# A change to a kernel

A Trainium2 kernel in raw Bass. Each change is traced through the code before it is run; then its result is given, and at the end why.

## The inputs

From the reference program:

~~~python
D_MODEL = 1024
BATCH = 1
SEQ = 512
DEPTH = 2
DEC_BATCH = 8
DEC_SEQ = 4
PAST_LEN = 4096
PAGE_SIZE = 128
HG_HEADS = 4
HG_DK = 128
HG_DV = 128
GLA_HEADS = 4
GLA_DK = 64
GLA_DV = 128
GLA_RANK = 16
GLA_GATE_NORM = 16.0
ML_HEADS = 4
ML_DK = 128
ML_DV = 128
N_BRANCH = 3
BRANCH_W = 512
D_FF = 2816
CHUNK = 64
EPS = 1e-6
NEG_BIG = -1e30
_SPLIT_SIZES = (
    HG_HEADS * HG_DK, HG_HEADS * HG_DK, HG_HEADS * HG_DV, HG_HEADS * HG_DV,
    GLA_HEADS * GLA_DK, GLA_HEADS * GLA_DK, GLA_HEADS * GLA_DV, GLA_HEADS * GLA_DV,
    GLA_RANK,
    ML_HEADS * ML_DK, ML_HEADS * ML_DK, ML_HEADS * ML_DV, ML_HEADS * ML_DV,
    ML_HEADS, ML_HEADS,
    N_BRANCH * D_MODEL,
)
D_IN = int(sum(_SPLIT_SIZES))
_SPLIT_IDX = [int(v) for v in np.cumsum(_SPLIT_SIZES)[:-1]]
kernel_name = "hybrid_hgrn2_gla_mlstm_macaron_step"
_drawn_inputs = setup_inputs
def setup_inputs(seed: int = 0) -> dict:
    key = jax.random.key(seed)
    ks = jax.random.split(key, 32)
    nrm = lambda k, shape, scale: jax.random.normal(k, shape, jnp.float32) * scale
    gain = lambda k, shape: 1.0 + nrm(k, shape, 0.02)
    hd = (DEPTH, DEC_BATCH)
    return {
        "x_prompt": nrm(ks[0], (BATCH, SEQ, D_MODEL), 1.0),
        "x_sample": nrm(ks[1], (DEC_BATCH, DEC_SEQ, D_MODEL), 1.0),
        "state_hgrn": nrm(ks[2], hd + (HG_HEADS, HG_DK, HG_DV), 0.5),
        "state_gla": nrm(ks[3], hd + (GLA_HEADS, GLA_DK, GLA_DV), 1.0),
        "state_mlstm_C": nrm(ks[4], hd + (ML_HEADS, ML_DK, ML_DV), 0.5),
        "state_mlstm_n": nrm(ks[5], hd + (ML_HEADS, ML_DK), 0.5),
        "state_mlstm_m": nrm(ks[6], hd + (ML_HEADS,), 1.0),
        "ffn1_norm": gain(ks[7], (DEPTH, D_MODEL)),
        "ffn1_w_up": nrm(ks[8], (DEPTH, D_MODEL, 2 * D_FF), D_MODEL ** -0.5),
        "ffn1_w_down": nrm(ks[9], (DEPTH, D_FF, D_MODEL), D_FF ** -0.5),
        "mix_norm": gain(ks[10], (DEPTH, D_MODEL)),
        "w_in": nrm(ks[11], (DEPTH, D_MODEL, D_IN), D_MODEL ** -0.5),
        "hgrn_lb_raw": nrm(ks[12], (DEPTH, HG_HEADS * HG_DK), 0.1),
        "hgrn_out_norm": gain(ks[13], (DEPTH, HG_DV)),
        "gla_w_gate_lr": nrm(ks[14], (DEPTH, GLA_RANK, GLA_HEADS * GLA_DK), GLA_RANK ** -0.5),
        "gla_b_gate": nrm(ks[15], (DEPTH, GLA_HEADS * GLA_DK), 0.1),
        "gla_out_norm": gain(ks[16], (DEPTH, GLA_DV)),
        "mlstm_b_i": nrm(ks[17], (DEPTH, ML_HEADS), 0.1),
        "mlstm_b_f": jnp.linspace(3.0, 6.0, ML_HEADS, dtype=jnp.float32)[None, :] + nrm(ks[18], (DEPTH, ML_HEADS), 0.1),
        "mlstm_out_norm": gain(ks[19], (DEPTH, ML_DV)),
        "w_branch": nrm(ks[20], (DEPTH, N_BRANCH, BRANCH_W, D_MODEL), BRANCH_W ** -0.5),
        "w_out": nrm(ks[21], (DEPTH, D_MODEL, D_MODEL), D_MODEL ** -0.5),
        "ffn2_norm": gain(ks[22], (DEPTH, D_MODEL)),
        "ffn2_w_up": nrm(ks[23], (DEPTH, D_MODEL, 2 * D_FF), D_MODEL ** -0.5),
        "ffn2_w_down": nrm(ks[24], (DEPTH, D_FF, D_MODEL), D_FF ** -0.5),
        "final_norm": gain(ks[25], (D_MODEL,)),
    }
def setup_inputs(seed=0):
    import zlib
    import numpy as np
    out = dict(_drawn_inputs(seed))
    spreads = {}
    factors = {'ffn1_norm': 2.777,
     'hgrn_out_norm': 17.89,
     'gla_out_norm': 20.216,
     'mlstm_out_norm': 23.489,
     'ffn2_norm': 5.245,
     'final_norm': 7.84}
    for name, (base, spread) in spreads.items():
        noise = np.random.default_rng([zlib.crc32(name.encode()), seed]).standard_normal(out[name].shape)
        drawn = base * np.exp(spread * noise) if base else spread * noise
        out[name] = jnp.asarray(drawn.astype(out[name].dtype))
    for name, factor in factors.items():
        out[name] = (out[name] * factor).astype(out[name].dtype)
    return out
~~~

## The kernel

This version passes the check below. Parts that the changes do not touch are left out, as marked.

~~~python
import itertools
import numpy as np
from contextlib import ExitStack
import concourse.bass as bass
from concourse import mybir
F32, F32R, U8 = mybir.dt.float32, mybir.dt.float32r, mybir.dt.uint8
ALU = mybir.AluOpType
ACT = mybir.ActivationFunctionType
P = 128
D_MODEL, D_FF, DEPTH = 1024, 2816, 2
SEQ, DEC_B, DEC_T = 512, 8, 4
SMP = DEC_B * DEC_T
TOK = SEQ + SMP
HALF = TOK // 2
KT = D_MODEL // P
HEADS, CH = 4, 128
# ... lines 17 to 20 left out
ROOT_EPS = 1e-3 * (P // 32) ** 0.5
TINY = 1e-36
HUGE = 1e37
FF_BLOCK = 8
# ... lines 25 to 27 left out
HALF_FAST, FAST = FF_TILES // 2 - 1, FF_TILES - 2
# ... lines 29 to 31 left out
UP_AT = (2, 18, 34)
# ... lines 33 to 50 left out
PIECES = FFN2_D0 + FFN_PIECES
TILE_BASE = [EXTRA + l * TILES for l in range(DEPTH)]
PIECE_BASE = [EXTRA + l * STREAM for l in range(DEPTH)]
# ... lines 54 to 56 left out
ONE = 1
# ... lines 58 to 61 left out
P_HN, P_BG, P_BI, P_BF, P_LR = 24, 27, 29, 30, 31
NPAR = P_LR + 256
# ... lines 64 to 132 left out
DRAM_AT = {p: dram_of(x) for p, x in zip(PIECE_AT, TILE_LIST)}
# ... lines 134 to 154 left out
class Chain:
# ... lines 156 to 162 left out
    def link(self, ins):
        self.did(ins)
        self.sync()
def build(nc, wst, xT, par_d, lb_d, const_d, lvm_d, fg_d, st_h, st_g, st_c, st_n, st_m,
          yT, p_h, p_g, p_c, p_n, s_h, s_g, s_c, s_n, s_m, x_keep):
    ctx = ExitStack()
    with ctx:
        top = [(nc.sbuf_base + 31) // 32 * 32]
        def sb(name, shape, dt=F32, at=None):
            size = 1 if dt == U8 else 4
            for d in shape[1:]:
                size *= d
            if at is None:
                at = top[0]
                top[0] += (size + 31) // 32 * 32
            return nc.alloc_sbuf_tensor_at(name, shape, dt, offset=at), at
        X, X_at = sb("X", [P, KT, TOK])
        Hh, _ = sb("Hh", [P, KT, TOK], F32R)
        Hl, _ = sb("Hl", [P, KT, TOK], F32R)
        raw, _ = sb("raw", [P, RAW, 1024])
        Wh, _ = sb("Wh", [P, RING, 1024], F32R)
        Wl, _ = sb("Wl", [P, RING, 1024], F32R)
        const, _ = sb("const", [P, NCONST])
        ones, _ = sb("ones", [P, P])
        par, _ = sb("par", [P, NPAR])
        parL, _ = sb("parL", [P, DEPTH, 31])
        lvm, _ = sb("lvm", [P, LEVELS * P], U8)
        lbs, _ = sb("lbs", [P, DEPTH, 4])
        lbc, _ = sb("lbc", [P, 8])
        lbt, _ = sb("lbt", [P, 24])
        fg, _ = sb("fg", [P, KT])
        epsc, _ = sb("epsc", [P, 2])
        wn, _ = sb("wn", [P, KT])
        tmp, tmp_at = sb("tmp", [P, 6, TOK])
        vblk, _ = sb("vblk", [2 * SMP, 512], at=tmp_at + 3 * TOK * 4)
        qm, _ = sb("qm", [P, DEC_B * (SMP + DEC_T)], at=tmp_at + 4 * TOK * 4)
        nPb, _ = sb("nPb", [P, HEADS, NCH - 1, SMP], at=tmp_at + 5 * TOK * 4)
        qnS, _ = sb("qnS", [P, HEADS, SMP], at=tmp_at + 5 * TOK * 4 + HEADS * (NCH - 1) * SMP * 4)
        osb, _ = sb("osb", [P, P], at=tmp_at + 4 * TOK * 4 + DEC_B * (SMP + DEC_T) * 4)
        dec, _ = sb("dec", [P, HEADS, NCH])
        decs, _ = sb("decs", [P, HEADS, DEC_B])
        wrow, _ = sb("wrow", [P, TOK])
        colG, _ = sb("colG", [P, 16])
        colW, _ = sb("colW", [P, 16])
        colS, _ = sb("colS", [2 * SMP, 8])
        nst, nst_at = sb("nst", [SMP + HEADS, P])
        nS, _ = sb("nS", [P, SMP])
        nP, _ = sb("nP", [P, HEADS, NCH])
        nO, _ = sb("nO", [P, SMP + HEADS])
        nOt, _ = sb("nOt", [SMP + HEADS, P], at=nst_at)
        m0, _ = sb("m0", [HEADS, DEC_B])
        mO, _ = sb("mO", [HEADS, 1 + DEC_B])
        mch, _ = sb("mch", [HEADS, 1 + NCH])
# ... lines 216 to 222 left out
        kts, _ = sb("kts", [2 * SMP, 4, P])
        sst = [sb("sst0", [P, DEC_B, P])[0], sb("sst1", [P, DEC_B, P], at=tmp_at)[0]]
        rows, _ = sb("rows", [P, 6, TOK], at=gates_at)
        glr, _ = sb("glr", [16, TOK], at=gates_at + 6 * TOK * 4)
# ... lines 227 to 229 left out
        Al, f2 = sb("Al", [P, FF_BLOCK, TOK], F32R, arena + FF_BLOCK * TOK * 4)
        Mh, _ = sb("Mh", [P, KT, TOK], F32R, b_at)
        Ml, _ = sb("Ml", [P, KT, TOK], F32R, b_at + KT * TOK * 4)
        pair, _ = sb("pair", [P, 4, 512], at=vts_at)
        Sh, _ = sb("Sh", [P, 7, 512], F32R, kbuf_at)
        Sl, _ = sb("Sl", [P, 7, 512], F32R, kbuf_at + 7 * 512 * 4)
# ... lines 236 to 241 stand in the diff
        tx = [sb("tx0", [P, 4, TOK], at=f1 + 4 * TOK * 4)[0], sb("tx1", [P, 4, TOK], at=f2 + 4 * TOK * 4)[0]]
        SETS = [setA, setB, setA]
        R0 = [s[:, 0:4, :] for s in SETS]
        R1 = [s[:, 4:8, :] for s in SETS]
        R2 = [s[:, 8:12, :] for s in SETS]
        R3 = [s[:, 12:16, :] for s in SETS]
        KB = [kbuf[:, :, :], R1[1][:, 2:4, :], R1[2]]
# ... lines 249 to 252 left out
        dps = [ctx.enter_context(nc.psum_tensor(f"dense{i}", [P, 2, 512], F32)) for i in range(2)]
        SA = ctx.enter_context(nc.psum_tensor("SA", [P, 2, 512], F32))
        SB = ctx.enter_context(nc.psum_tensor("SB", [P, 2, 512], F32))
# ... lines 256 to 262 left out
        slot_free = [sem(f"slot_free{i}") for i in range(2)]
        consts_in = sem("consts_in")
        par_in = sem("par_in")
        x_in = [sem(f"x_in{i}") for i in range(4)]
        silu_done, ffn_gate = sem("silu_done"), sem("ffn_gate")
        wn_in, mix_clear = sem("wn_in"), sem("mix_clear")
        t_ab, t_sum, t_hi, t_lo = sem("t_ab"), sem("t_sum"), sem("t_hi"), sem("t_lo")
        pair_began, sum_began = sem("pair_began"), sem("sum_began")
# ... lines 271 to 281 left out
        norm_h, norm_hi, norm_lo = sem("norm_h"), sem("norm_hi"), sem("norm_lo")
# ... lines 283 to 306 left out
        sq_in = sem("sq_in")
        y_ready, y_out = sem("y_ready"), sem("y_out")
# ... lines 309 to 325 left out
        def hidden_at(i, a, b):
            at = a + 2 - b * FF_BLOCK
            return slice(at, at + 1) if isinstance(i, int) else bass.ds(i + at, 1)
        def slot(q):
# ... lines 330 to 332 left out
        def _(sp):
            sp.sem_inc(raw_free, RAW)
            def load(p, source, j, cols=1024):
                sp.wait_ge(raw_free, p + 1)
                sp.dma_start(raw[:, j, 0:cols], wst[source, :, 0:cols]).then_inc(raw_in[j], 16)
            def load_two(p, source, cols=1024):
                for j in range(2):
                    load(p + j, source + j, j, cols)
            def load_pair(n, source):
                sp.wait_ge(q_lo, ONE + n * HALF_DVE)
                sp.sem_inc(pair_began, 1)
                sp.wait_ge(q_lo_pool, ONE + n * HALF_POOL)
                for t in range(2):
                    sp.dma_start(pair[:, 2 * t:2 * t + 2, :].rearrange("p a c -> p (a c)"),
                                 wst[source + t, :, :]).then_inc(pair_in, 16)
            def load_seven(f, i):
                if i in FAST_AT:
                    c = FAST_AT.index(i)
                    sp.wait_ge(sum_up[c], 16 * SUM_STEPS * f)
                    sp.sem_inc(pair_began, 1)
                    sp.wait_ge(sum_three, 16 * THREE_STEPS * (3 * (f - 1) + c + 1))
                    sp.sem_inc(pair_began, 1)
                at, n = gate_piece(f, i), (f - 1) * FAST + i
                done = ONE + LOW0[f] + (i - 1) * DVE_LO
                def low_made(q):
                    sp.wait_ge(q_lo, done + BY_DVE.index(q) + 1 if i else ONE + LOW0[f])
                low_made(A11)
                sp.dma_start(slot(A11), wst[at, :, 0:512]).then_inc(a11_in, 16)
                sp.wait_ge(q_lo_pool, ONE + POOL0[f] + i * POOL_LO)
                sp.dma_start(pair[:, S2:S1 + 1, :], w_sums[0:2, n, :, :].rearrange("s p c -> p s c")).then_inc(s21_in, 16)
                low_made(A12)
                sp.dma_start(slot(A12), wst[at, :, 512:1024]).then_inc(a12_in, 16)
                low_made(S4)
                sp.dma_start(wsum[:, 0:2, :], w_sums[2:4, n, :, :].rearrange("s p c -> p s c")).then_inc(s34_in, 16)
                low_made(A22)
                sp.dma_start(slot(A22), wst[at + 1, :, 512:1024]).then_inc(a22_in, 16)
            def half_ffn(p0):
# ... lines 370 to 376 stand in the diff
                        load_pair(HALF_AT[b] + i, off + 2 + i * 4)
                    with sp.Fori(0, KT // 2) as i:
                        load_two(p0 + DOWN_AT[1][b] + i * 2, off + 2 * nf + i * 2, nf * P)
            def ffn(f, p0, d0):
                for t in range(4):
                    load(p0 + t, d0 + t, t % 2)
                load_seven(f, 1)
                for b, nf in enumerate((FF_BLOCK, FF_BLOCK, FF_LAST)):
                    for m in range(KT):
# ... lines 386 to 390 left out
                        load(p0 + DOWN_AT[0][b] + m, d0 + 24 * b + 2 * nf + m, m % 2, nf * P)
            for L in range(DEPTH):
# ... lines 393 to 396 left out
                for p in range(MIX_PIECES):
                    at, source = PIECE_BASE[L] + (MIX_P0 + p), L * PIECES + (MIX_D0 + DRAM_AT[p])
                    if p == MIX_PIECES - 4:
                        sp.wait_ge(mix_clear, L + 1)
                        sp.sem_inc(pair_began, 1)
                        load_seven(2 * L + 1, 0)
                    if p in SINGLE:
                        half = slice(SINGLE[p] * 512, SINGLE[p] * 512 + 512)
                        sp.wait_ge(raw_free, at + 1)
                        sp.dma_start(raw[:, p % 2, half], wst[source, :, half]).then_inc(raw_in[p % 2], 16)
                    else:
                        load(at, source, p % 2)
                ffn(2 * L + 1, PIECE_BASE[L] + FFN2_P0, L * PIECES + FFN2_D0)
        @block.gpsimd
        def _(pool):
# ... lines 412 to 431 left out
            def chunk(f, c):
                i0, i1 = FAST_AT[c], FAST_AT[c + 1]
                at, n0, n1 = gate_piece(f, i0), (f - 1) * FAST + i0, (f - 1) * FAST + i1
# ... lines 435 to 474 left out
            def lows(f, i):
                for q in BY_POOL:
                    pool.wait_ge(q_hi, (PAIR0[f] + i) * 7 + (q + 1))
                    pool.tensor_tensor(Sl[:, q, :], slot(q), f32(Sh[:, q, :]), ALU.subtract).then_inc(q_lo_pool, 1)
# ... lines 479 to 500 left out
            def ffn(f, p0):
# ... lines 502 to 505 left out
                for b, nf in enumerate((FF_BLOCK, FF_BLOCK, FF_LAST)):
                    one(p0 + DOWN_AT[0][b], nf * P)
                    for i in range(FAST_AT[b] + 1, min(FAST_AT[b + 1] + 1, FAST)):
                        lows(f, i)
                    for m in range(1, KT):
                        one(p0 + DOWN_AT[0][b] + m, nf * P)
            for L in range(DEPTH):
# ... lines 513 to 522 left out
        def _(pe):
            def dense(p, t, ring, slot, use, hi, lo, k0, nk, first=None, part=None, opens=None, last=1):
                if part != 1:
                    pe.wait_ge(slot_free[slot], ONE + use)
                for k in range(nk) if part is None else range(part * nk // 2, (part + 1) * nk // 2):
# ... lines 528 to 532 left out
                    for n, (w, x) in enumerate(((Wh, hi), (Wh, lo), (Wl, hi))):
                        for a in range(2):
                            mm = pe.matmul(dps[slot][:, a, 0:HALF], w[:, ring, w0:w0 + 128],
                                           x[:, k, a * HALF:(a + 1) * HALF],
                                           start=(k == 0 and n == 0), stop=(k == nk - 1 and n == 2))
                    if k == 0 and (k0 == 0 if opens is None else opens):
                        pe.wait_ge(tile_done, ONE + t)
                        pe.sem_inc(w_used, 1)
# ... lines 541 to 550 stand in the diff
                def up(t, i, first=None, part=None):
                    dense(PIECE_BASE[L] + (p0 + t) + i * 2, TILE_BASE[L] + (t0 + t) + i * 2, t % RING, t % 2,
                          TILE_BASE[L] // 2 + (t0 + t) // 2 + i, hi, lo, 0, KT, first, part)
                f = 2 * L + which
                alternate = f == 0
                def fast(i):
                    n = PAIR0[f] + i
                    h0, h1 = slice(0, HALF), slice(HALF, TOK)
                    T = [[w[which][:, :, j, :] for j in range(4)] for w in (Th, Tl)]
                    pe.wait_ge(prod_read, n * 5 + (5 if alternate else 2))
                    for q, out, opens, copied, read, x in (
# ... lines 562 to 573 left out
                        if q == S2:
                            pe.wait_ge(t_lo, L * 8 + (which * 4 + 4))
# ... lines 576 to 579 left out
                        for k in range(4):
                            for m, (w, xs) in enumerate(((Sh, x[0]), (Sh, x[1]), (Sl, x[0]))):
                                mm = pe.matmul(out, w[:, q, k * 128:(k + 1) * 128], xs[:, k, :],
                                               start=(opens and k == 0 and m == 0), stop=(k == 3 and m == 2),
                                               skip_group_check=True)
                        mm.then_inc(prod_done, 1)
# ... lines 586 to 613 left out
            def sample_products(br):
                for hh in range(HEADS):
                    mm = pe.matmul(SB[0:SMP, 0, hh * SMP:(hh + 1) * SMP], KB[br][:, kt(br, hh), SEQ:TOK],
# ... lines 617 to 633 left out
            def step(L, s):
# ... lines 635 to 639 left out
                mm = None
                Q, K, V = R0[br], KB[br], R2[br]
                Tk, att_ = KTOK[br], att
                if kind == "rows":
                    pe.wait_ge(lr_used, L * 2 + 1)
                    for i in range(2):
                        for a in range(2):
                            bank = (SA, SB)[i]
                            mm = pe.matmul(bank[:, a, 0:HALF], par[0:16, P_LR + i * 128:P_LR + (i + 1) * 128],
                                           glr[:, a * HALF:(a + 1) * HALF], start=True, stop=True)
                elif kind == "cols":
# ... lines 651 to 660 left out
                    mm = tpose(SB[:, 0, 0:SMP], nst[0:SMP, :], ident[0:SMP, 0:SMP])
                elif kind == "v":
                    for i in range(2):
                        for c in range(NCH):
                            tpose(SA[:, i, c * CH:(c + 1) * CH], V[:, 2 * h + i, c * CH:(c + 1) * CH], ident)
                        mm = both(SB[0:2 * SMP, 0, i * P:(i + 1) * P], V[:, 2 * h + i, SEQ:TOK], ident)
                elif kind == "d":
                    for i in range(2):
                        hh = 2 * h + i
                        for c in range(NCH):
                            cs = slice(c * CH, (c + 1) * CH)
                            mm = pe.matmul(SA[:, i, cs], K[:, kt(br, hh), cs], Q[:, hh, cs], start=True, stop=True)
                    if h == 0:
                        mm = sample_products(br)
                elif kind == "lv":
                    bs, hf = 1 << h, 1 << (h - 1)
                    for hh in range(0, HEADS, 2 if br == 1 else 1):
                        for c in range(NCH):
                            col = (hh % 2) * 256 + c * 64
                            if br == 1:
                                qs = Q[:, hh:hh + 2, c * CH:(c + 1) * CH].rearrange("p h (n b) -> p h n b", b=bs)
                                o = SA[:, hh // 2, :].rearrange("p (h n) -> p h n", h=2)
                                for s0 in range(0, CH, bs) if hf >= 32 else (0,):
                                    e, n = (s0 + hf, 1) if hf >= 32 else (CH, CH // bs)
                                    o0 = c * 64 + s0 // bs * hf
                                    mm = pe.matmul(o[s0:e, :, o0:o0 + n * hf].rearrange("p h (n b) -> p h n b", b=hf),
# ... lines 687 to 689 left out
                            if hf >= 32:
                                for s0 in range(0, CH, bs):
                                    o0 = col + s0 // bs * hf
                                    mm = pe.matmul(SA[s0:s0 + hf, hh // 2, o0:o0 + hf],
# ... lines 694 to 698 left out
                            mm = pe.matmul(SA[:, hh // 2, col:col + 64], K[:, kt(br, hh), c * CH:(c + 1) * CH],
                                           q, start=True, stop=True)
                    if h <= S_LEVELS:
                        mm = sample_products(br)
                elif kind == "a":
# ... lines 704 to 711 left out
                    mm = pe.matmul(SB[:, 0, 64:96], s1, wrow[32:36, SEQ:TOK], start=True, stop=True)
                elif kind == "k":
                    nt = 2 if br == 1 else 4
                    for i in range(nt):
                        if h == 0:
                            for c in range(NCH):
                                mm = tpose((SA, SB)[i // 2][:, i % 2, c * CH:(c + 1) * CH],
# ... lines 719 to 721 left out
                    if h == 1:
                        mm = state_query(L, br, 0, SA[:, 1, 0:P])
# ... lines 724 to 764 left out
                elif kind == "o":
# ... lines 766 to 771 left out
                    mm = pe.matmul(SA[:, 1, 0:SMP], osb[:, :], stack, start=True, stop=True)
                elif kind == "z":
# ... lines 774 to 781 left out
                    for a in range(2):
                        mm = pe.matmul(SA[:, a, 0:HALF], ones[:, :], tmp[:, 2, a * HALF:(a + 1) * HALF],
                                       start=True, stop=True)
                    if h < HEADS - 1:
                        mm = state_query(L, br, h + 1, SA[:, 0, HALF:HALF + P])
# ... lines 787 to 792 left out
            for L in range(DEPTH):
# ... lines 794 to 811 left out
                for m in range(KT):
                    tile(L, WO + m, Hh, Hl, first=(mg_lo, L * KT) if m == 0 else None,
                         last=2 if m == KT - 1 else 1)
# ... lines 815 to 817 left out
        def _(act):
# ... lines 819 to 823 left out
            def act_norm(n):
# ... lines 825 to 827 left out
                ch.link(act.activation(halves(tmp[:, 2, :]), SB[:, :, 0:HALF], ACT.Ln, bias=epsc[:, 0:1],
                                       scale=1.0 / D_MODEL))
# ... lines 830 to 852 left out
            def ffn(L, t0, norm_no, which):
# ... lines 854 to 879 left out
                def scaled(k):
                    if k > 1:
                        act.wait_ge(t_lo, L * 8 + (which * 4 + k - 1))
                    for a, m in enumerate((k, k + 4)):
                        act.activation(tx[k % 2][:, a, :], X[:, m, :], ACT.Copy,
                                       scale=weights[:, m:m + 1]).then_inc(t_ab, 1)
                def combined_hi(k):
                    act.wait_ge(t_sum, L * 32 + (which * 16 + 4 * k + 4))
                    act.activation(Th[which][:, k, :, :].rearrange("p a b -> p (a b)"),
                                   tx[k % 2][:, 2:4, :].rearrange("p a b -> p (a b)"), ACT.Copy).then_inc(t_hi, 1)
                act.preload_act_table_set(LN_EXP)
                if not which:
                    act.wait_ge(wn_in, L + 1)
# ... lines 893 to 897 left out
                for b, nf in enumerate((FF_BLOCK, FF_BLOCK, FF_LAST)):
                    if b == 0:
                        for j in range(2):
                            use = TILE_BASE[L] // 2 + (t0 // 2 + j + 1)
                            act.wait_ge(slot_free[0], ONE + use)
# ... lines 903 to 907 left out
                            act.wait_ge(slot_free[1], ONE + use)
                            act.activation(Ah[:, j:j + 1, :], tmp[:, j:j + 1, :], ACT.Copy).then_inc(ffn_hi, 1)
                            if j == 0:
                                combined_hi(3)
                    if alternate:
                        with act.Fori(1 if b == 0 else 0, nf // 2) as i:
                            n = HALF_AT[b] + i
                            for q, src in ((A11, pair[:, 0, :]), (S2, wsum[:, 1, :]), (S1, wsum[:, 0, :]),
# ... lines 916 to 922 left out
                                act.activation(Sh[:, q, :], src, ACT.Copy).then_inc(q_hi, 1)
                            use = TILE_BASE[L] // 2 + (t0 + UP_AT[b]) // 2 + 1 + i
                            act.wait_ge(slot_free[0], ONE + use)
                            act.activation(tmp[:, 4, :], tmp[:, 4, :], ACT.Silu).then_inc(silu_done, 1)
                            act.wait_ge(prod_done, 7 + n * 7 + 1)
                            act.activation(tmp[:, 3, 0:HALF], SA[:, 0, 0:HALF], ACT.Copy).then_inc(prod_copy, 1)
                            act.wait_ge(slot_free[1], ONE + use)
                            act.activation(Ah[:, bass.ds(i * 2, 1), :], tmp[:, 0:1, :], ACT.Copy).then_inc(ffn_hi, 1)
                            act.wait_ge(prod_done, 7 + n * 7 + 3)
                            act.activation(tmp[:, 1, HALF:TOK], SB[:, 0, 0:HALF], ACT.Copy).then_inc(prod_copy, 1)
# ... lines 933 to 936 left out
                            act.activation(Ah[:, bass.ds(i * 2 + 1, 1), :], tmp[:, 1:2, :], ACT.Copy).then_inc(ffn_hi, 1)
# ... lines 938 to 942 left out
                            products(0, FAST - 2, b)
                            products(0, FAST - 1, b, False)
                    if b == 0 and f == 0:
                        act.preload_act_table_set(LN_EXP)
                        act.wait_ge(const_ready, 1)
                        act.activation(lbt[:, 8:16], lbt[:, 8:16], ACT.Exp).then_inc(const_ready, 1)
# ... lines 949 to 955 stand in the diff
                    else:
                        square_and_hi(Mh, m, PG["mix"], m % 2, use, pre_hi)
            def square_and_hi(dst, m, g0, slot, use, done):
                def square():
                    act.activation(tmp[:, 4 + m % 2, :], X[:, m, :], ACT.Square).then_inc(sq_in, 1)
                act.wait_ge(slot_free[slot], ONE + use)
                if m == KT - 1:
                    square()
                act.activation(dst[:, m, :], X[:, m, :], ACT.Copy,
# ... lines 965 to 970 stand in the diff
                slot = (MIX_T0 + t) % 2
                ps = dps[slot][:, :, 0:HALF]
                free = slot_free[slot]
                if t in range(HG, GQ) or t in range(GG, GV):
                    tile_wait(L, t)
                    act.wait_ge(free, ONE + TILE_BASE[L] // 2 + (MIX_T0 + t) // 2)
                    act.activation(halves(tmp[:, t % 2, :]), ps, ACT.Sigmoid).then_inc(sig_done, 1)
                elif t in range(HF, HG):
                    tile_wait(L, t)
                    act.activation(halves(R1[0][:, t - HF, :]), ps, ACT.Sigmoid).then_inc(sig_done, 1)
                    act.activation(halves(kbuf[:, t - HF, :]), ps, ACT.Sigmoid, scale=-1.0).then_inc(free, 1)
                elif t in range(GQ, GK):
                    tile_wait(L, t)
                    for e in range(2):
                        ins = act.activation(halves(R0[1][64 * e:64 * e + 64, 2 * (t - GQ) + e, :]),
                                             dps[slot][64 * e:64 * e + 64, :, 0:HALF], ACT.Copy, scale=0.125)
# ... lines 987 to 989 left out
                elif t in range(HI, HF) or t in range(GK, GG) or t in range(GV, G0) or ML_AT.get(t, 12) < 12:
                    tile_wait(L, t)
                    scale = 1.0
# ... lines 993 to 998 left out
                    else:
                        u = ML_AT[t]
                        dst = (R0, R1, R2)[u // 4][2][:, u % 4, :]
                        if u // 4 == 1:
                            scale = float(P) ** -0.5
                    act.activation(halves(dst), ps, ACT.Copy, scale=scale).then_inc(free, 1)
# ... lines 1005 to 1028 left out
            def step(L, s):
# ... lines 1030 to 1058 left out
                elif kind == "k":
                    nt = 2 if br == 1 else 4
                    if h == 0:
                        for i in range(nt):
                            src = (SA, SB)[i // 2]
                            if br == 2:
                                for c in range(NCH):
                                    cs = slice(c * CH, (c + 1) * CH)
                                    ch.did(act.activation(Tk[:, i, cs], src[:, i % 2, cs], ACT.Copy,
                                                          scale=colW[:, c * 4 + i:c * 4 + i + 1]))
                            elif i % 2 == 0:
                                ch.did(act.activation(Tk[:, i:i + 2, 0:SEQ], src[:, :, :], ACT.Copy))
                    else:
                        ch.did(act.activation(osb[:, :], SA[:, 1, 0:P], ACT.Copy))
                        for i in range(nt if br == 2 else 0):
                            ch.did(act.activation(kts[:, i, :], SA[0:2 * SMP, 0, i * P:(i + 1) * P], ACT.Copy,
                                                  scale=colS[:, 4 + i:5 + i]))
# ... lines 1076 to 1082 left out
                elif kind == "den":
                    for dst, bank in ((tmp[:, 5, :], SA), (wrow, SB)):
                        act.activation(dst[:, 0:SEQ], bank[:, 0, :], ACT.Square, scale=ROOT_EPS).then_inc(den_sq, 1)
                        act.activation(dst[:, SEQ:TOK], bank[:, 1, 0:SMP], ACT.Square,
                                       scale=ROOT_EPS).then_inc(den_sq, 1)
                elif kind == "o":
# ... lines 1089 to 1093 left out
                    if br == 2:
                        act.activation(tmp[:, 2, 0:SEQ], SA[:, 0, :], ACT.Square).then_inc(num_sq, 1)
                        act.activation(tmp[:, 2, SEQ:TOK], SA[:, 1, 0:SMP], ACT.Square).then_inc(num_sq, 1)
                    ch.did(act.activation(O[:, h, 0:SEQ], SA[:, 0, :], ACT.Copy))
                    ch.did(act.activation(O[:, h, SEQ:TOK], SA[:, 1, 0:SMP], ACT.Copy))
                    if br < 2:
                        ch.did(act.activation(tmp[:, 2, 0:SEQ], SA[:, 0, :], ACT.Square))
                        ch.did(act.activation(tmp[:, 2, SEQ:TOK], SA[:, 1, 0:SMP], ACT.Square))
# ... lines 1102 to 1105 left out
                elif kind == "z":
                    idx = L * 12 + (br * 4 + h)
                    ch.link(act.activation(halves(tmp[:, 5, :]), SA[:, :, 0:HALF], ACT.Ln,
                                           bias=epsc[:, 1:2] if br == 2 else epsc[:, 0:1],
                                           scale=1.0 / P))
                    act.activation(tmp[:, 5, :], tmp[:, 5, :], ACT.Exp, scale=-0.5).then_inc(h_rs, 1)
                    if h < HEADS - 1:
                        ch.did(act.activation(osb[:, :], SA[:, 0, HALF:HALF + P], ACT.Copy))
                    act.wait_ge(h_of, idx + 1)
                    act.activation(OH[br][:, h, :], O[:, h, :], ACT.Copy).then_inc(h_hi, 1)
                    if br != 1 or h % 2 == 1:
                        act.wait_ge(st_upd, idx + 1)
                        dma_state(L, st_no(br, h), True)
                ch.sync()
# ... lines 1120 to 1126 stand in the diff
            act.dma_start(lbt[:, 0:8], lb_d).then_inc(consts_in, 16)
            act.dma_start(fg[:, :], fg_d).then_inc(consts_in, 16)
            act.wait_ge(par_in, 16)
            for m in range(KT):
                act.wait_ge(x_in[m // 2], 16)
                act.activation(Hh[:, m, :], X[:, m, :], ACT.Copy,
                               scale=parL[:, DEPTH - 1, m:m + 1]).then_inc(norm_hi, 1)
            for m in range(KT):
                act.activation(gates[:, m, :], X[:, m, :], ACT.Square).then_inc(sq_in, 1)
            act.wait_ge(lvm_done, 1)
            for L in range(DEPTH):
# ... lines 1138 to 1140 left out
                act.dma_start(x_keep, X[:, :, :]).then_inc(x_store, 16)
# ... lines 1142 to 1144 left out
                for s in ORDER:
                    if s[0] == "tile":
                        if s[1] >= SMALL:
                            tile(L, s[1])
                        if s[1] == GV:
                            for g in (MIX_T0 + GV - 2, MIX_T0 + GV - 1):
                                act.wait_ge(slot_free[g % 2], ONE + TILE_BASE[L] // 2 + (g // 2 + 1))
                            dma_state(L, 1, False)
                    elif s[0] == "out":
                        act.dma_start(s_m[L, :, :], mO[:, :]).then_inc(out_sem, 16)
                        act.wait_ge(x_store, L * 16 + 16)
                        for m in range(KT + 1):
                            if m < KT:
                                act.wait_ge(mg_f, (L * KT + m) + 1)
                                act.activation(Hh[:, m, :], X[:, m, :], ACT.Copy).then_inc(mg_hi, 1)
                            if m:
                                act.wait_ge(mg_lo, L * KT + m)
                                act.dma_start(X[:, m - 1, :], x_keep[:, m - 1, :]).then_inc(x_back[m - 1], 16)
# ... lines 1163 to 1169 left out
                act.wait_ge(pe_step, ONE + (L + 1) * NSTEPS)
                act.wait_ge(dve_step, ONE + (L + 1) * NSTEPS)
                act.sem_inc(mix_clear, 1)
                for m in range(KT):
                    g = MIX_T0 + WO + m
                    square_and_hi(Mh, m, PG["ffn2"], g % 2, TILE_BASE[L] // 2 + (g // 2 + 1), norm_hi)
# ... lines 1176 to 1185 stand in the diff
            dve.sem_inc(dlink, ONE)
            dve.sem_inc(dve_step, ONE)
            dve.sem_inc(slot_free[1], ONE)
            dve.sem_inc(prod_read, 5)
            dve.sem_inc(q_lo, ONE)
            TT, TS, STT = dve.tensor_tensor, dve.tensor_scalar, dve.scalar_tensor_tensor
            def square_sum(n, m):
# ... lines 1193 to 1199 stand in the diff
            def ssq_end():
                ch.sync()
                dve.sem_inc(ssq_ready, 1)
            def scaled_lo(dst, hi, m, g, n, his=norm_hi, los=norm_lo):
                dve.wait_ge(his, n * KT + (m + 1))
                STT(dst[:, m, :], X[:, m, :], g, f32(hi[:, m, :]), ALU.mult, ALU.subtract).then_inc(los, 1)
            def mix_norm(L):
                n, g0, rs = L * 3 + 1, PG["mix"], tmp[:, 2, :]
                def h(k):
                    if k > 1:
                        dve.wait_ge(norm_lo, n * KT + (k - 1))
                    STT(tmp[:, k % 2, :], X[:, k, :], par[:, g0 + k:g0 + k + 1], rs,
                        ALU.mult, ALU.mult).then_inc(norm_h, 1)
                def lo(k):
                    dve.wait_ge(norm_hi, n * KT + (k + 1))
                    TT(Hl[:, k, :], tmp[:, k % 2, :], f32(Hh[:, k, :]), ALU.subtract).then_inc(norm_lo, 1)
                def hq_scale(t):
                    g = MIX_T0 + t
                    dve.wait_ge(tile_done, ONE + TILE_BASE[L] + (g + 1))
                    TT(halves(R0[0][:, t, :]), dps[g % 2][:, :, 0:HALF], halves(rs), ALU.mult).then_inc(
                        slot_free[g % 2], 1)
# ... lines 1221 to 1236 left out
            def low(f, i, q):
                dve.wait_ge(q_hi, (PAIR0[f] + i) * 7 + (q + 1))
                TT(Sl[:, q, :], slot(q), f32(Sh[:, q, :]), ALU.subtract).then_inc(q_lo, 1)
# ... lines 1240 to 1264 left out
            def ffn(L, t0, norm_no, which):
# ... lines 1266 to 1358 left out
                for b, nf in enumerate((FF_BLOCK, FF_BLOCK, FF_LAST)):
# ... lines 1360 to 1412 left out
                    if b == 0 and which == 0:
# ... lines 1414 to 1416 left out
                    if b < 2:
                        with dve.Fori(0, 2) as i:
                            for j in range(4):
                                dve.wait_ge(tile_done, ONE + TILE_BASE[L] + (t0 + DOWN_AT[alternate][b] + j + 1) + i * 4)
                                xs = X[:, bass.ds(i * 4 + j, 1), :].rearrange("p a (b c) -> p (a b) c", b=2)
                                STT(xs, dps[j % 2][:, :, 0:HALF], 0.5, xs, ALU.mult,
                                    ALU.add).then_inc(slot_free[j % 2], 1)
                ssq_start()
                for m in range(KT):
                    t = t0 + DOWN_AT[alternate][2] + m
                    dve.wait_ge(tile_done, ONE + TILE_BASE[L] + (t + 1))
# ... lines 1428 to 1436 stand in the diff
                    if m < KT - 1:
                        square_sum(norm_no + 1, m)
                    if which and L + 1 < DEPTH:
                        first_lows(f + 1, m)
            def tile(L, t):
                g = MIX_T0 + t
                slot = g % 2
                ps = dps[slot][:, :, 0:HALF]
                free = slot_free[slot]
# ... lines 1446 to 1457 left out
                elif t == SMALL:
                    dve.wait_ge(tile_done, ONE + TILE_BASE[L] + (g + 1))
                    ch.did(dve.tensor_copy(halves(glr[:, :]), dps[slot][0:16, :, 0:HALF]))
                    ch.did(dve.tensor_copy(halves(rows[0:4, 0, :]), dps[slot][32:36, :, 0:HALF]))
                    ch.did(dve.tensor_copy(halves(rows[0:4, 1, :]), dps[slot][64:68, :, 0:HALF]))
# ... lines 1463 to 1680 left out
            def branch(L, br, m):
# ... lines 1682 to 1684 left out
                slot = g % 2
                dve.wait_ge(tile_done, ONE + TILE_BASE[L] + (g + 1))
                gt = MIX_T0 + GATE_TILE[br, m]
                dve.wait_ge(slot_free[gt % 2], ONE + TILE_BASE[L] // 2 + (gt // 2 + 1))
                dst = X if br == 0 else gates
                TT(halves(dst[:, m, :]), dps[slot][:, :, 0:HALF], halves(gates[:, m, :]),
                   ALU.mult).then_inc(slot_free[slot], 1)
                if br:
                    dve.wait_ge(slot_free[slot], ONE + TILE_BASE[L] // 2 + (g // 2 + 1))
# ... lines 1694 to 1702 left out
            def merged_lo(L, m):
                dve.wait_ge(mg_hi, (L * KT + m) + 1)
                TT(Hl[:, m, :], X[:, m, :], f32(Hh[:, m, :]), ALU.subtract).then_inc(mg_lo, 1)
# ... lines 1706 to 1711 left out
            dve.sem_inc(wn_in, 1)
            for m in range(KT):
                dve.wait_ge(x_in[m // 2], 16)
                scaled_lo(Hl, Hh, m, parL[:, DEPTH - 1, m:m + 1], 0)
            for n in (4, 2, 1):
                dve.wait_ge(sq_in, KT)
# ... lines 1718 to 1723 left out
            for L in range(DEPTH):
                lr = C_SEL + L * 256
                ch.did(dve.tensor_copy(par[:, 0:31].unsqueeze(1), parL[:, L:L + 1, :]))
                ch.did(dve.tensor_copy(par[0:16, P_LR:NPAR], const[96:112, lr:lr + 256]))
# ... lines 1728 to 1741 left out
                for m in range(KT):
# ... lines 1743 to 1745 left out
                    TT(halves(X[:, m, :]), dps[g % 2][:, :, 0:HALF], halves(X[:, m, :]),
                       ALU.add).then_inc(slot_free[g % 2], 1)
                    dve.wait_ge(slot_free[g % 2], ONE + TILE_BASE[L] // 2 + (g // 2 + 1))
                    if m == KT - 1:
                        square_sum(L * 3 + 2, m)
                    scaled_lo(Ml, Mh, m, par[:, PG["ffn2"] + m:PG["ffn2"] + m + 1], L * 3 + 2)
                    if m < KT - 1:
                        square_sum(L * 3 + 2, m)
                    first_lows(2 * L + 1, m)
                dve.wait_ge(tile_done, ONE + TILE_BASE[L] + FFN2_T0)
                dve.sem_inc(slot_free[1], 1)
                ffn(L, FFN2_T0, L * 3 + 2, 1)
                dve.wait_ge(norm_lo, L * (3 * KT) + 4 * KT)
# ... lines 1759 to 1766 stand in the diff
    out = np.zeros((DEPTH, PIECES, P, 8, P), np.float32)
    for l in range(DEPTH):
        n = 0
        def put(tiles, at=0):
            nonlocal n
            out[l, n, :, at:at + tiles.shape[0], :] = tiles.transpose(1, 0, 2)
# ... lines 1773 to 1784 left out
        at = np.cumsum([0] + sizes)
        part = [w[:, at[i]:at[i + 1]] for i in range(len(sizes))]
# ... lines 1787 to 1830 left out
def kernel(**inputs):
# ... lines 1832 to 1836 left out
    par = np.zeros((P, DEPTH, P_LR), np.float32)
# ... lines 1838 to 1881 left out
~~~

## The check

Each version is built for the chip and then run in the instruction-level simulator with its race detector on. The run must end, and the outputs must be finite and agree with the reference within bounds. A version can fail by a data race, a semaphore race, a deadlock, NaN or inf, wrong values, a read of memory that it has not written, or a refusal by the build. The simulator fills memory that was never written with NaN and refuses most reads of bytes that still belong to an earlier tile.

## Change 1, to the kernel above

~~~diff
--- before.py
+++ after.py
@@ -236,6 +236,7 @@
         wsum, _ = sb("wsum", [P, 3, 512], at=kbuf_at + 14 * 512 * 4)
         assert gates_at + KT * TOK * 4 == kbuf_at + 17 * 512 * 4
         hx_at = X_at + KT * TOK * 4
+        gained, _ = sb("gained", [P, KT, TOK], at=hx_at)
         Th = [sb("ThM", [P, 4, 4, HALF], F32R, b_at)[0], sb("ThH", [P, 4, 4, HALF], F32R, hx_at)[0]]
         Tl = [sb("TlM", [P, 4, 4, HALF], F32R, b_at + KT * TOK * 4)[0],
               sb("TlH", [P, 4, 4, HALF], F32R, hx_at + KT * TOK * 4)[0]]
@@ -370,7 +371,11 @@
                 for b, nf in enumerate((FF_BLOCK, FF_BLOCK, FF_LAST)):
                     off = b * 24
                     if b == 0:
-                        load_two(p0, 0)
+                        sp.dma_start(X[:, 0:2, :], xT[:, 0:2, :]).then_inc(x_in[0], 16)
+                        load(p0, 0, 0)
+                        sp.wait_ge(x_in[2], 16)
+                        sp.sem_inc(pair_began, 1)
+                        load(p0 + 1, 1, 1)
                         load_two(p0 + 2, 2)
                     with sp.Fori(1 if b == 0 else 0, nf // 2) as i:
                         load_two(p0 + UP_AT[b] + i * 2, off + i * 4)
@@ -541,10 +546,16 @@
                 if part != 0:
                     mm.then_inc(tile_done, last)
             def rms(n):
+                last = n == 3 * DEPTH
                 pe.wait_ge(ssq_ready, n + 1)
                 for a in range(2):
                     mm = pe.matmul(SB[:, a, 0:HALF], ones[:, :], tmp[:, 3, a * HALF:(a + 1) * HALF],
-                                   start=True, stop=True)
+                                   start=True, stop=not last)
+                if last:
+                    pe.wait_ge(sq_in, n * KT + KT)
+                    for a in range(2):
+                        mm = pe.matmul(SB[:, a, 0:HALF], ones[:, :], tmp[:, 5, a * HALF:(a + 1) * HALF],
+                                       start=False, stop=True)
                 mm.then_inc(rms_sum, 1)
             def ffn(L, t0, p0, norm_no, which):
                 hi, lo = ((Hh, Hl), (Mh, Ml))[which]
@@ -949,7 +960,9 @@
                         act.preload_act_table_set("silu_and_others")
                 for m in range(KT):
                     use = TILE_BASE[L] // 2 + (t0 + DOWN_AT[alternate][2] + m) // 2 + 1
-                    if which:
+                    if f == 2 * DEPTH - 1:
+                        square_and_gain(m, m % 2, use)
+                    elif which:
                         square_and_hi(Hh, m, 0, m % 2, use, norm_hi)
                         if L + 1 < DEPTH:
                             first_highs(f + 1, m)
@@ -965,6 +978,10 @@
                                scale=par[:, g0 + m:g0 + m + 1]).then_inc(done, 1)
                 if m < KT - 1:
                     square()
+            def square_and_gain(m, slot, use):
+                act.wait_ge(slot_free[slot], ONE + use)
+                act.activation(tmp[:, 4 + m % 2, :], X[:, m, :], ACT.Square).then_inc(sq_in, 1)
+                act.activation(gained[:, m, :], X[:, m, :], ACT.Copy, scale=fg[:, m:m + 1]).then_inc(norm_hi, 1)
             def tile_wait(L, t):
                 act.wait_ge(tile_done, ONE + TILE_BASE[L] + (MIX_T0 + t + 1))
             def tile(L, t):
@@ -1120,7 +1137,7 @@
                 act.sem_inc(act_step, 1)
             act.preload_act_table_set(LN_EXP)
             act.dma_start(parL[:, :, :], par_d).then_inc(par_in, 16)
-            for i in range(4):
+            for i in range(1, 4):
                 act.dma_start(X[:, 2 * i:2 * i + 2, :], xT[:, 2 * i:2 * i + 2, :]).then_inc(x_in[i], 16)
             act.dma_start(const[:, :], const_d).then_inc(consts_in, 16)
             act.dma_start(kbuf[:, 0:2, 0:448], lvm_d).then_inc(consts_in, 16)
@@ -1176,10 +1193,10 @@
                     first_highs(2 * L + 1, m)
                 ffn(L, FFN2_T0, L * 3 + 2, 1)
             act_norm(3 * DEPTH)
-            for k in range(KT):
-                act.wait_ge(y_ready, k + 1)
-                act.dma_start(yT[:, k, :], X[:, k, :]).then_inc(y_out, 16)
-            act.wait_ge(y_out, 16 * KT)
+            for k in range(0, KT, 2):
+                act.wait_ge(y_ready, k // 2 + 1)
+                act.dma_start(yT[:, k:k + 2, :], X[:, k:k + 2, :]).then_inc(y_out, 16)
+            act.wait_ge(y_out, 16 * (KT // 2))
         @block.vector
         def _(dve):
             ch = Chain(dve, dlink)
@@ -1193,7 +1210,7 @@
                 ch.sync()
                 dve.wait_ge(sq_in, n * KT + (m + 1))
                 ch.did(TT(tmp[:, 3, :], tmp[:, 3, :], tmp[:, 4 + m % 2, :], ALU.add))
-                if m == KT - 1:
+                if m == KT - (2 if n == 3 * DEPTH else 1):
                     ssq_end()
             def ssq_start():
                 ch.did(dve.memset(tmp[:, 3, :], 0.0))
@@ -1428,9 +1445,11 @@
                     STT(halves(X[:, m, :]), dps[m % 2][:, :, 0:HALF], 0.5, halves(X[:, m, :]), ALU.mult,
                         ALU.add).then_inc(slot_free[m % 2], 1)
                     dve.wait_ge(slot_free[m % 2], ONE + TILE_BASE[L] // 2 + (t // 2 + 1))
-                    if m == KT - 1:
+                    if m == KT - 1 and norm_no + 1 < 3 * DEPTH:
                         square_sum(norm_no + 1, m)
-                    if which:
+                    if norm_no + 1 == 3 * DEPTH:
+                        pass
+                    elif which:
                         scaled_lo(Hl, Hh, m, par[:, m:m + 1], norm_no + 1)
                     else:
                         scaled_lo(Ml, Mh, m, par[:, PG["mix"] + m:PG["mix"] + m + 1], L, pre_hi, pre_lo)
@@ -1759,8 +1778,10 @@
                 ch.link(dve.tensor_copy(wn[:, :], par[:, 0:KT]))
                 dve.sem_inc(wn_in, 1)
             dve.wait_ge(rs_ready, 3 * DEPTH + 1)
-            for k in range(KT):
-                STT(X[:, k, :], X[:, k, :], fg[:, k:k + 1], tmp[:, 2, :], ALU.mult, ALU.mult).then_inc(y_ready, 1)
+            dve.wait_ge(norm_hi, 3 * DEPTH * KT + KT)
+            for k in range(0, KT, 2):
+                TT(X[:, k:k + 2, :], gained[:, k:k + 2, :], tmp[:, 2:3, :].to_broadcast([P, 2, TOK]),
+                   ALU.mult).then_inc(y_ready, 1)
 def _tiles(w):
     return w.reshape(w.shape[0] // P, P, w.shape[1] // P, P).transpose(0, 2, 1, 3)
 def weight_stream(a):
~~~

### Trace

**Step 1. The hunks in order.**
- `gained`: new F32 view [P, 8, 544] at `hx_at`, the bytes after `X`.
- `half_ffn`: `load_two(p0, 0)` is split. SP also loads `X[:, 0:2, :]` with `x_in[0]`, and waits on `x_in[2]` with an added `pair_began` increment.
- `rms`: for n = 6 it adds two matmuls from `tmp[:, 5]` into `SB`, behind `sq_in >= 56`.
- ScalarE `ffn` tail: for f = 3, `square_and_gain` replaces `square_and_hi`, touching `tmp[4..5]`, `gained`, `sq_in` and `norm_hi`.
- ScalarE start: `range(1, 4)`, so it no longer loads X part 0.
- Output: four two-tile DMAs, waiting `y_ready` 1..4 and finally `y_out` 64.
- `square_sum`: for n = 6 `ssq_end` comes at m = 6.
- VectorE `ffn` tail: for norm 6, no square_sum of m = 7 and no `scaled_lo`.
- VectorE end: waits `norm_hi >= 56`, then four TT instructions with a broadcast operand.

**Step 2. Does `gained` overlap something live?** TOK = 544, so KT*TOK*4 = 17408 bytes, a multiple of 32. `X` ends at `hx_at`, and `Hh` begins there with the same size. `ThH` is [4, 4, 272] words, also 17408 bytes. `gained` therefore covers exactly `Hh`, and so `Th[1]`. The removed call `square_and_hi(Hh, m, ...)` wrote these same bytes behind the same `slot_free` wait. At m = 0 the wait needs VectorE's STT of down tile 0 of block 2, which waits for that tile's `tile_done`. MATMULs complete in program order, so products issued before that tile have finished reading. The full `fast` call order is left out, so only that ordering is claimed. The fourth FFN's moving operands are `Mh`/`Ml`, not `Hh`.

**Step 3. The X load on SP.** Part 0 still receives one DMA of 16 on `x_in[0]`, and the consumers wait `x_in[m // 2] >= 16`. `xT[:, 0:2, :]` matches the destination. SP waits for `x_in[2]`, which ScalarE increments by a DMA behind no printed wait that depends on SP's later loads. That leaves no visible cycle. `pair_began` is incremented after waits in `load_pair` and `load_seven`; no printed line waits on it. Whether an unprinted line does is unseen.

**Step 4. Counts of `sq_in`.** The start gives 8 (norm 0). Each later norm gives 8, since `square_sum` for norm n waits `n * KT + (m + 1)`. Norm 6 runs from 49 to 56. PE's wait of 6*8 + 8 = 56 is met by the square of m = 7, which `square_and_gain(7, ...)` issues after STT 7 has freed its slot. Nothing in that square waits on PE's rms, so this wait closes.

**Step 5. Is `tmp[:, 5]` overwritten too early?** Square 7 writes `tmp[5]`, last read by the sum of m = 5. `square_sum(6, 6)` begins with `ch.sync()`, which covers that sum, and precedes STT 7 on VectorE. The `slot_free` wait of square 7 needs STT 7. For a middle trip, square 4 writes `tmp[4]` after STT 4, which follows `square_sum(3)` and its sync over sum 2. Both are ordered. PE reads `tmp[5]` afterwards, and the next printed use, `act_norm(6)`, writes `tmp[2]`.

**Step 6. The accumulation.** `SB` is [P, 2, 512] fp32, so a = 0 and a = 1 lie in different 2 KiB banks. Start in bank 0 does not clear bank 1's bits, as the Trainium skill's PSUM page gives a zero region of one bank times the written quadrants. The second pair with `start=False` adds to the first. Tiles 0..6 come from `tmp[3]` and tile 7 from `tmp[5]`, giving the whole sum once. `ssq_ready` rises after m = 6 because `KT - 2` = 6 and `ssq_end` syncs the last add. The operands are plain fp32 in SBUF.

**Step 7. The removed instructions on VectorE.** `scaled_lo` ended in `.then_inc(los, 1)` with `los=norm_lo`. For norm 6 the new branch is `pass`, which removes eight `norm_lo` increments. Which waits go with them? The loop tail on VectorE reads:

`ffn(L, FFN2_T0, L * 3 + 2, 1)`
`dve.wait_ge(norm_lo, L * (3 * KT) + 4 * KT)`

Its indentation is that of the `ffn` call, in the body of `for L in range(DEPTH)`, and the following context line `ch.link(dve.tensor_copy(wn[:, :], par[:, 0:KT]))` has it too. No condition excludes L = 1.

**Step 8. Count `norm_lo` by hand.**
- Start, norm 0: 8.
- L = 0 mix, norm 1, `lo(k)`: 16. The first FFN's tail uses `pre_lo` and adds none.
- L = 0, `Ml` for norm 2: 24.
- L = 0, second FFN tail, norm 3: 32. The wait needs 0 + 32 and is met.
- L = 1 mix, norm 4: 40.
- L = 1, norm 5: 48.
- L = 1, second FFN tail, norm 6: formerly 56, now still 48.

The wait at L = 1 needs 24 + 32 = 56.

**Step 9. Could an unseen increment supply the missing eight?** `mix_norm` has `dve.wait_ge(norm_lo, n * KT + (k - 1))` to order reuse of `tmp[k % 2]`. That only protects the buffer if exactly n*8 increments precede the norm, which fits 8 per norm. The calls of `lo` lie in lines left out, but the formula fixes its contribution. `first_lows` concerns the `Sl` pieces, and `low` increments `q_lo`. The mixer's merged residues use `mg_lo`. No printed line adds another `norm_lo`, and nothing in the change restores the removed ones.

**Step 10. What follows from the stall.** VectorE remains at 48 < 56 after its last FFN. It never reaches the `wn` copy, the `rs_ready` wait or the four TT writes. ScalarE can finish `act_norm(6)`, then waits at `y_ready >= 1` for ever. No engine has work left that raises `norm_lo`.

**Step 11. The remaining output code.** `norm_hi` keeps its eight increments and reaches 56. TT shapes are [P, 2, 544] for `gained` and for `tmp[:, 2:3, :]` broadcast, both inputs starting at partition 0. Four `y_ready` increments match waits 1..4, and 4*16 = 64 matches `y_out`. This part is consistent, though unreachable.

**Step 12. Forecast.** The buffer alias, the split square sum and the halved output counts hold as printed. The missing `norm_lo` increments strand an unconditional wait on every schedule. The run is expected to stop without finishing, as a deadlock in VectorE's second layer tail, before any `yT` store.

Verdict before the run: it deadlocks (chance of passing: 4 in 100).

### Result

The version deadlocked.

~~~text
DeadlockException: Deadlock detected!
simulate(): machine quiescent with 6 timeline(s) still parked — deadlock:
  The program has branches, so an instruction said to be still to come may never run.
  Core 0: DVE is stuck at I-33458 (TensorCopy, kernel.py:1778): norm_lo (Sem152) is 48 and must be >= 56. Everything found on this core that adds to it has run; DVE I-32619 (TensorScalarPtr, kernel.py:1222) is the last in program order.
  Core 0: PL is stuck at I-33481 (EventSemaphore): barrier_Pool_Activation_PE_DVE_SP_gather (Sem96) is 2 and must be >= 4. ACT I-33472 (Drain, just after kernel.py:1198) would add 1, but comes 5 instructions after I-27994, where ACT is stuck; 1 more instruction would add to it.
  Core 0: ACT is stuck at I-27994 (DMACopy, kernel.py:1198): y_ready (Sem201) is 0 and must be >= 1. DVE I-33463 (TensorTensor, kernel.py:1783) would add 1, but comes 3 instructions after I-33458, where DVE is stuck; 3 more instructions would add to it.
  Core 0: PE is stuck at I-33475 (EventSemaphore, just after kernel.py:557): barrier_Pool_Activation_PE_DVE_SP_release (Sem97) is 0 and must be >= 1. PL I-33482 (EventSemaphore) would add 4, but comes 1 instruction after I-33481, where PL is stuck.
  Core 0: SP is stuck at I-33479 (EventSemaphore, just after kernel.py:338): barrier_Pool_Activation_PE_DVE_SP_release (Sem97) is 0 and must be >= 1. PL I-33482 (EventSemaphore) would add 4, but comes 1 instruction after I-33481, where PL is stuck.
~~~

## Trying a fix

Steps 7 and 8 found it: DVE is stuck with `norm_lo` at 48 of 56. The third `wn` copy and `wn_in` increment serve no further layer, since the printed reader waits for at most `L + 1`. Keeping that tail for L = 0 drops the impossible wait.

~~~diff
--- before.py
+++ after.py
@@ -1775,7 +1775,8 @@
                 dve.sem_inc(slot_free[1], 1)
                 ffn(L, FFN2_T0, L * 3 + 2, 1)
-                dve.wait_ge(norm_lo, L * (3 * KT) + 4 * KT)
-                ch.link(dve.tensor_copy(wn[:, :], par[:, 0:KT]))
-                dve.sem_inc(wn_in, 1)
+                if L + 1 < DEPTH:
+                    dve.wait_ge(norm_lo, L * (3 * KT) + 4 * KT)
+                    ch.link(dve.tensor_copy(wn[:, :], par[:, 0:KT]))
+                    dve.sem_inc(wn_in, 1)
             dve.wait_ge(rs_ready, 3 * DEPTH + 1)
             dve.wait_ge(norm_hi, 3 * DEPTH * KT + KT)
~~~

At L = 0 the count reaches 32, as before. At L = 1 VectorE goes on to `rs_ready` and `norm_hi >= 56`, which order the reads of `X` and the writes of `gained` before the four products. No printed stuck engine waits on `wn_in`. The remaining risk is a fault in the output products or DMAs, which the deadlock kept from running, or a value error; their counts and shapes agree as printed. Chance of passing: 88 in 100.

The patched version passed the check.

The run confirms that the guard cures the fault: the check, including the output products and DMAs, passes, though the patched version was not run on a chip. It gives up only the last layer's `wn` refresh, with its wait and `wn_in` increment, and no part of the change. Guarding the `norm_lo` wait alone is another candidate, not run. Calling the copy the "third" rests on a left-out line; the printed loop holds two. That nothing else needs the last refresh also rests on lines left out.

## Why change 1 failed

The deciding rule is semaphore arithmetic in the code: a wait for at least a count is met only if the increments left in the program reach it. Before the change, eight `scaled_lo` calls in the last FFN's tail supplied what the loop's unconditional wait asked for. A chip would hang too: the Trainium skill's page on debugging hangs lists unsatisfiable semaphore waits as a cause. Not run on a chip.

The trace in hindsight. The forecast before the first run was right, and steps 7, 8 and 10 decided it. Step 2's last sentence is false as it stands, though it holds for the `up` tiles: `fast` also takes `Th[which]`, which in the fourth FFN lies on the bytes of `Hh`, so safety there rests on the order of products and down tiles. Step 2 leaned on the left-out `fast` call order, step 3 on unseen waits for `pair_began`, and step 9 on left-out lines of `mix_norm`. The message settles step 9: everything found on the core that adds to `norm_lo` had run, and the count was 48. The patched version keeps the `gained` alias, the split X load and the split square sum, so the doubts in steps 2 and 3 produced no failure in the simulator. The trace named no second fault, and the passing run showed none.

To carry over. When a change drops increments of a cumulative semaphore, recount every later wait on that semaphore, including one at the end of a loop body that also runs in the last trip.
